# Transformer layer: windowed attention, gated recurrence, cross-attention and gated feed-forward

A Trainium2 kernel in Tile, and a series of changes to it. Each change is traced through the code, then its result is given.

The kernel runs one layer over 2048 tokens, with the columns of the input projection kept in the DRAM buffer `z_d`. The first 1024 tokens are projected by `in_block`, for most column pairs with a seven-product block scheme, and the second 1024 by `in_cols`. In the projections, matmul operands are split into a high and a low half, and three products per pair accumulate into one PSUM bank. The generators `swa` and `hgrn` then load 128-token slices of `z_d` (up to 256 tokens for the keys) through `self.load` for windowed attention and for a recurrence with state `W`. Tile pools with a fixed `bufs` per tag hold the buffers; the framework orders engines and DMAs from the recorded accesses, and `behind` adds extra queue order on four engines.

## The inputs

The reference program's inputs, by name, type and shape:

~~~text
x: float32 [1, 2048, 1024]
mem: float32 [1, 256, 1024]
w_in: float32 [1, 1024, 2816]
sinks: float32 [1, 8]
hgrn_lb: float32 [2, 512]
hgrn_onorm: float32 [1, 128]
w_out: float32 [1, 1024, 1024]
g_mix_pre: float32 [1, 1024]
g_mix_post: float32 [1, 1024]
g_mem: float32 [1, 1024]
g_x_pre: float32 [1, 1024]
g_x_post: float32 [1, 1024]
wq_x: float32 [1, 1024, 1024]
wk_x: float32 [1, 1024, 1024]
wv_x: float32 [1, 1024, 1024]
wo_x: float32 [1, 1024, 1024]
g_ffn_pre: float32 [1, 1024]
g_ffn_post: float32 [1, 1024]
w_gate: float32 [1, 1024, 2816]
w_up: float32 [1, 1024, 2816]
w_down: float32 [1, 2816, 1024]
~~~

## The kernel

This version passes the check below. Parts that the changes do not touch are left out, as marked.

~~~python
import contextlib
import itertools
import numpy as np
import concourse.bacc as _bacc
import concourse.bass as bass
import concourse.tile as tile
from concourse import bass_utils, mybir
from concourse.masks import make_identity
F32 = mybir.dt.float32
F32R = mybir.dt.float32r
I32 = mybir.dt.int32
AF = mybir.ActivationFunctionType
ALU = mybir.AluOpType
AX = mybir.AxisListType
P = 128
T = 2048
D = 1024
M = 256
DIN = 2816
DFF = 2816
KT = D // P
NFF = DFF // P
NB = 2
TB = T // NB
NPB = TB // P
NT = T // P
EPS = 1e-6
BIG = 1e30
C_KA, C_VA, C_QH, C_FH, C_IH, C_GH = 512, 640, 768, 1280, 1792, 2304
def f32(ap):
    return ap.bitcast(F32)
def tc_pool(tc, name):
    return tc.tile_pool(name=name, bufs=2, space=bass.MemoryType.PSUM, reuse_waits="tile")
FOUR = {k: (k, 2) for k in "gtsh"}
MOST = dict(g=("m", 6), t=("m", 6), s=("s", 2), h=("s", 2))
class Layer:
    def __init__(self, tc, I, out):
        self.tc = tc
        self.nc = tc.nc
        self.I = I
        self.out = out
    def small(self, role, w=1):
        self._n += 1
        return self.sm.tile([P, w], F32, tag=role, name=f"{role}_{self._n}")
    def io_tile(self, tag):
        self._n += 1
        return self.io.tile([P, D], F32, tag=tag, name=f"{tag}_{self._n}", bufs=3 if tag == "x" else 2)
    def banks(self, at, name, **bufs):
        self.psum = at.enter_context(tc_pool(self.tc, name))
        self.kinds = bufs
    def bank(self, kind):
        self._n += 1
        tag, bufs = self.kinds[kind]
        return self.psum.tile([P, 512], F32, tag=tag, name=f"ps{tag}_{self._n}", bufs=bufs)
    def load(self, dst, src):
        self.nc.sync.dma_start(dst, src)
    def store(self, dst, src):
        self.nc.sync.dma_start(dst, src)
    def store_late(self, dst, src):
        self.nc.gpsimd.dma_start(dst, src)
    def put(self, dst, src):
        self.nc.scalar.dma_start(dst, src)
    def gain_tile(self):
        self._n += 1
        return self.gp.tile([P, D], F32, tag="g", name=f"g_{self._n}")
    def extra_tile(self):
        self._n += 1
        return self.st_pool.tile([P, D], F32, tag="extra", name=f"extra_{self._n}", bufs=1)
    def gain(self, ap):
        g = self.gain_tile()
        self.load(g, ap[0:1, :].broadcast_to([P, D]))
        return g
# ... lines 73 to 96 left out
    def transpose_split(self, u, hi_of, lo_of, kinds="sh"):
        nc = self.nc
        for q in range(2):
            ps = self.bank(kinds[q])
            for j in range(4):
                k = 4 * q + j
                nc.tensor.transpose(ps[:, j * P:(j + 1) * P], u[:, k * P:(k + 1) * P], self.ident)
            pv = ps.rearrange("p (j t) -> p j t", j=4)
            nc.scalar.activation(hi_of(q), pv, AF.Copy)
            nc.vector.tensor_tensor(lo_of(q), pv, f32(hi_of(q)), ALU.subtract)
    def raw_tile(self):
        self._n += 1
        return self.wp.tile([P, D], F32, tag="raw", name=f"raw_{self._n}", bufs=3)
    def split_tiles(self):
        self._n += 1
        hi = self.wp.tile([P, D], F32R, tag="hi", name=f"whi_{self._n}", bufs=3)
        lo = self.wp.tile([P, D], F32R, tag="lo", name=f"wlo_{self._n}", bufs=3)
        return hi, lo
    def split(self, raw, hi, lo, engine="P"):
        nc = self.nc
        if engine == "A":
            nc.scalar.activation(hi, raw, AF.Copy)
        else:
            nc.gpsimd.tensor_scalar(hi, raw, 1.0, 1.0, ALU.mult, ALU.mult)
        nc.vector.tensor_tensor(lo, raw, f32(hi), ALU.subtract)
    def wcols(self, w, c, engine="P"):
        raw = self.raw_tile()
        self.load(raw, w[c])
        hi, lo = self.split_tiles()
        self.split(raw, hi, lo, engine)
        return (hi.rearrange("p (k c) -> p k c", k=KT), lo.rearrange("p (k c) -> p k c", k=KT))
    def mm3(self, ps, pairs, part=None):
        nc = self.nc
        n = len(pairs)
        for i, ((ah, al), (bh, bl)) in enumerate(pairs):
            if part is not None and i * 2 // n != part:
                continue
            nc.tensor.matmul(ps, ah, bh, start=(i == 0), stop=False)
            nc.tensor.matmul(ps, ah, bl, start=False, stop=False)
            nc.tensor.matmul(ps, al, bh, start=False, stop=(i == n - 1))
    def run(self):
# ... lines 138 to 151 left out
        with (
            tc.tile_pool(name="cst", bufs=1) as self.cst,
            tc.tile_pool(name="sm", bufs=3, **kw) as self.sm,
            tc.tile_pool(name="edge", bufs=1, side="right") as edge,
        ):
            self.consts()
            for pool in (self.cst, edge):
                nc.gpsimd.memset(pool.tile([P, 24], F32, name="pad"), 0.0)
            with (
                tc.tile_pool(name="gp", bufs=1, **kw) as self.gp,
                tc.tile_pool(name="big", bufs=4, **kw) as self.big,
            ):
                self.mix()
    def mix(self):
        tc, I = self.tc, self.I
        kw = dict(reuse_waits="tile")
        with contextlib.ExitStack() as left:
            def pool(name, at, **k):
                return at.enter_context(tc.tile_pool(name=name, bufs=1, **k, **kw))
            self.mc = pool("mc", left)
            self.r_x = self.cst.tile([P, NT], F32, name="r_x")
            with (
                tc.tile_pool(name="t1", bufs=3, **kw) as self.ts,
                tc.tile_pool(name="t2", bufs=3, **kw) as self.tb,
                tc.tile_pool(name="s1", bufs=2, side="right", **kw) as self.st_pool,
                contextlib.ExitStack() as at,
            ):
                self.banks(at, "ps1", **MOST)
                self.raws, self.parts, self.sums = 3, 3, 3
                u = self.in_first()
            self.banks(left, "ps2", **FOUR)
            self.hg = pool("hg", left)
            self.wp = pool("wp", left)
            self.io = pool("io", left)
            with tc.tile_pool(name="sw", bufs=1, side="right", **kw) as self.sw:
                self.zero_tiles()
                swa = self.swa(range(NPB), "st")
                hgrn = self.hgrn(range(NPB), "h")
                cols = self.in_proj(1, u)
                for _ in range(2):
# ... lines 192 to 196 left out
                for _ in hgrn:
                    pass
                jobs = self.jobs()
                sums = self.w_sums()
                swa = self.swa(range(NPB, NT), "sth")
                for i, _ in enumerate(swa):
                    next(cols)
# ... lines 204 to 212 left out
            with tc.tile_pool(name="xp", bufs=1, side="right", **kw) as self.xp:
# ... lines 214 to 224 left out
            with (
                tc.tile_pool(name="t3", bufs=3, **kw) as self.ts,
                tc.tile_pool(name="t4", bufs=3, **kw) as self.tb,
                tc.tile_pool(name="s3", bufs=2, side="right", **kw) as self.st_pool,
                contextlib.ExitStack() as at,
            ):
                self.banks(at, "ps3", **MOST)
                self.raws, self.parts, self.sums = 6, 4, 5
                for _ in phases:
                    pass
    def consts(self):
        nc = self.nc
        self.ident = self.cst.tile([P, P], F32, name="ident")
        make_identity(nc, self.ident)
        self.mhalf = self.cst.tile([P, 8], F32, name="mhalf")
        nc.vector.memset(self.mhalf, -0.5)
    def fold_cross(self):
        nc, ph = self.nc, self.xp
        gx = ph.tile([P, KT], F32, name="gx")
        self.load(gx, self.I["g_x_pre"].rearrange("r (k p) -> p (r k)", p=P))
        nc.vector.tensor_scalar_mul(gx, gx, float(M) ** -0.5)
        g = self.gain(self.I["g_mem"])
        mT = [ph.tile([P, KT, M], F32R, name=f"mT{i}") for i in range(2)]
        raw_tile, split_tiles = self.raw_tile, self.split_tiles
        def projected(w):
            dst = [ph.tile([P, KT, M], F32R, tag=f"kv{i}", name=f"kv{i}_{self._n}") for i in range(2)]
            for j in range(KT):
                wh, wl = self.wcols(w, j, "A")
                ps = self.bank("sh"[j % 2])[:, :M]
                for part in range(2):
                    if part:
                        yield dst
                    self.mm3(ps, [((wh[:, k, :], wl[:, k, :]), (mT[0][:, k, :], mT[1][:, k, :])) for k in range(KT)],
                             part)
                nc.scalar.activation(dst[0][:, j, :], ps, AF.Copy)
                nc.vector.tensor_tensor(dst[1][:, j, :], ps, f32(dst[0][:, j, :]), ALU.subtract)
                yield dst
# ... lines 262 to 270 left out
        for d in (0, 4, 1, 5, 2, 6, 3, 7):
# ... lines 272 to 288 left out
            a, b = [ph.tile([P, D], F32, tag="qs", name=f"qs{d}_{i}", bufs=2) for i in range(2)]
# ... lines 290 to 298 left out
        for h in range(4):
            banks = [[self.bank(k) for k in "sh"] for _ in range(2)]
            for i in range(2):
                j = 2 * h + i
                raw = raw_tile()
                self.load(raw, self.I["wo_x"][j * P:(j + 1) * P, :])
                wh, wl = split_tiles()
                self.split(raw, wh, wl, "A")
                for mt in range(2):
                    ms = slice(mt * P, (mt + 1) * P)
                    ah, al = vT[0][:, j, ms], vT[1][:, j, ms]
                    for q in range(2):
                        sl = slice(q * 512, (q + 1) * 512)
                        nc.tensor.matmul(banks[mt][q], ah, wh[:, sl], start=(i == 0), stop=False)
                        nc.tensor.matmul(banks[mt][q], ah, wl[:, sl], start=False, stop=False)
                        nc.tensor.matmul(banks[mt][q], al, wh[:, sl], start=False, stop=(i == 1))
                if i == 0:
                    yield
            for mt in range(2):
                o = self.io_tile("xz"[mt])
                nc.scalar.activation(o[:, 0:512], banks[mt][0], AF.Copy)
                nc.vector.tensor_copy(o[:, 512:D], banks[mt][1])
                self.store(self.vo_d[(2 * h + mt) * P:(2 * h + mt + 1) * P, :], o)
            yield
    def mix_consts(self):
        nc, ph = self.nc, self.mc
        I = self.I
        lb = ph.tile([P, 2, 4], F32, name="lb")
        self.load(lb, I["hgrn_lb"].rearrange("r (h p) -> p r h", p=P))
        d = self.small("mc", 4)
        nc.gpsimd.tensor_tensor(d, lb[:, 0, :], lb[:, 1, :], ALU.subtract)
        t = self.small("mc", 4)
        nc.scalar.activation(t, d, AF.Tanh, scale=0.5)
        self.fa = ph.tile([P, 4], F32, name="fa")
        self.fb = ph.tile([P, 4], F32, name="fb")
        nc.vector.tensor_scalar(self.fa, t, 0.25, 0.75, ALU.mult, ALU.add)
        nc.vector.tensor_scalar(self.fb, t, -0.25, 0.25, ALU.mult, ALU.add)
        self.sink = ph.tile([P, 8], F32, name="sink")
        self.load(self.sink, I["sinks"][0:1, :].broadcast_to([P, 8]))
        self.nsink = ph.tile([P, 8], F32, name="nsink")
        nc.vector.tensor_scalar_mul(self.nsink, self.sink, -1.0)
        on = ph.tile([P, 1], F32, name="on_raw")
        self.load(on, I["hgrn_onorm"].rearrange("r p -> p r"))
        self.onorm = ph.tile([P, 1], F32, name="onorm")
        nc.vector.tensor_scalar_mul(self.onorm, on, 0.5)
        self.reset = ph.tile([P, 8, 64], F32, name="reset")
        nc.vector.memset(self.reset, 1.0)
        nc.vector.memset(self.reset[:, :, 0:1], 0.0)
        self.dl = ph.tile([P, 4, T // 64 + 1], F32, name="dl")
        nc.vector.memset(self.dl[:, :, 0:1], 0.0)
        self.G = ph.tile([P, NT, 4, 2], F32, name="G")
        self.G1 = ph.tile([P, NT, 4], F32, name="G1")
    def zero_tiles(self):
        nc, ph = self.nc, self.hg
        self.wmask = self.sw.tile([P, M], F32, name="wmask")
        nc.vector.memset(self.wmask, 0.0)
        nc.vector.memset(self.wmask[0:64, 192:256], BIG)
        nc.vector.memset(self.wmask[64:128, 0:64], BIG)
        cm = self.io.tile([P, P], F32, tag="u", name="cm", bufs=2)
        nc.vector.memset(cm, 1.0)
        nc.gpsimd.affine_select(cm, cm, [[1, P]], ALU.is_ge, 0.0, base=0, channel_multiplier=-1)
        nc.vector.memset(cm[0:64, 64:128], 0.0)
        self.cmask = ph.tile([P, P], I32, name="cmask")
        nc.vector.tensor_copy(self.cmask, cm)
        self.atz = []
        for i in range(2):
            a = ph.tile([P, 4, P], F32, name=f"atz{i}")
            nc.gpsimd.memset(a, 0.0)
            self.atz.append(a)
        self.vst_prev = None
        self.W = ph.tile([P, 4, P], F32, tag="W", name="W0", bufs=3)
        nc.gpsimd.memset(self.W, 0.0)
    ORDER = [(4, 5), (0, 1), (2, 3)] + [p for h in range(4) for p in ((10 + h, 6 + h), (14 + 2 * h, 15 + 2 * h))]
    def pair_tile(self):
        self._n += 1
        return self.st_pool.tile([P, 2, D], F32, tag="pair", name=f"pair_{self._n}", bufs=6)
    def xr_tile(self):
        self._n += 1
        return self.st_pool.tile([P, D], F32, tag="xr", name=f"xr_{self._n}", bufs=1)
    def normed(self, x, junk):
        nc = self.nc
        ss = self.small("n_s")
        nc.scalar.activation(junk, x, AF.Square, accum_out=ss)
        r = self.rstd([ss], D, "n")
        nc.vector.scalar_tensor_tensor(x, x, r, self.g_mix, ALU.mult, ALU.mult)
    def in_first(self):
        nc, I = self.nc, self.I
        self.r_u = self.mc.tile([P, NT], F32, name="r_u")
        g_t = self.mc.tile([P, KT], F32, name="g_t")
# ... lines 388 to 392 left out
        def tile():
            return self.pair_tile().rearrange("p a d -> p (a d)").rearrange("p (k t) -> p k t", k=4)
        def x_load(q, s):
            for k in range(4):
                self.load(raw[q, s][:, k, :], I["x_t"][2 * s + q, :, k, :])
        def first(q, s):
            t = T[key[q, s]]
            for k in range(4):
                g = g_t[:, 4 * q + k:4 * q + k + 1]
                nc.scalar.activation(t[:, 0, k, :], raw[q, s][:, k, :], AF.Copy, scale=g)
                nc.vector.scalar_tensor_tensor(t[:, 1, k, :], raw[q, s][:, k, :], g, f32(t[:, 0, k, :]),
                                               ALU.mult, ALU.subtract)
        def rows(s):
            stage.append(self.tb.tile([P, 4, D], F32, tag="T", name=f"x0_{s}", bufs=3))
            for i in range(4):
                self.load(stage[s][:, i, :], I["x"][(4 * s + i) * P:(4 * s + i + 1) * P, :])
# ... lines 409 to 417 left out
        def spread(b, s):
            ps = self.bank("sh"[s])
            with self.behind():
                for i in range(4):
                    n = NPB * b + 4 * s + i
                    nc.tensor.transpose(ps[:, i * P:(i + 1) * P], self.r_u[:, n:n + 1].broadcast_to([P, P]), self.ident)
            return ps
# ... lines 425 to 439 left out
        for s in range(2):
            for q in range(2):
                raw[q, s] = tile()
                self._n += 1
                T[key[q, s]] = self.big.tile([P, 2, 4, 512], F32R, tag="big", name=f"u0_{q}{s}")
        def fetch():
            for s in range(2):
                for q in range(2):
                    second[q, s] = tile()
                    self.load(second[q, s], I["x_t"][4 + 2 * s + q])
                    yield
# ... lines 451 to 460 left out
        def parted():
            for n in (1, 3, 2, 0):
# ... lines 463 to 466 left out
                t = self.big.tile([P, 2, 4, 512], F32R, tag="big", name=f"u1_{q}{s}")
# ... lines 468 to 476 left out
        def of(i, j, a, n):
            return raw[i, j][:, a:a + n, :]
# ... lines 479 to 496 left out
    def in_block(self, ca, cb, beside, get, between):
        nc, w = self.nc, self.I["w_in"]
        z, bare = [], []
        def load(t, j):
            for i, c in enumerate((ca, cb)):
                if between and i and not j:
                    between()
                self.load(t[:, i, :], w[c, :, j * 512:(j + 1) * 512])
        def stream(kind):
            for _ in range(2):
                next(iter(get), None)
            return self.streamed(load, 4, kind, tiled=True)
        def out(i, j, a, b):
# ... lines 510 to 532 left out
            else:
                self._n += 1
                t = self.st_pool.tile([P, 512], F32, tag="part", name=f"th_{self._n}", bufs=self.parts)
                nc.scalar.activation(t, a, AF.Tanh, scale=0.5)
                nc.vector.scalar_tensor_tensor(zs, t, 1.0, a, ALU.add, ALU.mult)
        def after():
            def rows(n):
                t = self.xr_tile()
                with self.behind():
                    self.load(t, self.I["x"][TB + n * P:TB + (n + 1) * P, :])
                return t
            while self.r_bc is None:
                yield
            if bare[0]:
                for i in range(2):
                    with self.behind():
                        nc.gpsimd.tensor_tensor(z[0][:, i, :], z[0][:, i, :], self.r_bc, ALU.mult)
            t = rows(beside[0]) if beside else None
            c0 = ca * P
            if C_FH <= c0 < C_IH:
                h = (c0 - C_FH) // P
                if h < 3:
                    e = self.pair_tile()
                    e1, e2 = e[:, 0, :], e[:, 1, :]
                else:
                    e1, e2 = self.gain_tile(), self.xr_tile()
                yield from self.decays(0, h, z[0][:, 0, :], e1, e2)
                for j in range(2):
                    sl = slice(j * 512, (j + 1) * 512)
                    nc.vector.scalar_tensor_tensor(z[0][:, 1, sl], z[0][:, 1, sl], -0.5 * float(P) ** -0.5,
                                                   e1[:, sl], ALU.mult, ALU.mult)
            for i, c in enumerate((ca, cb)):
                (self.store if c < 18 else self.store_late)(self.z_d[c * P:(c + 1) * P, 0:TB], z[0][:, i, :])
            for _ in range(1 if C_FH <= c0 < C_IH else 3):
                yield
            for n in beside:
# ... lines 569 to 572 left out
                ss = self.small("n_s")
                with self.behind():
                    nc.scalar.activation(t, t, AF.Square, accum_out=ss)
                self.rstd([ss], D, "n", self.r_u[:, NPB + n:NPB + n + 1])
                yield
        return stream, out, after, None
    def in_proj(self, b, u):
        order = [c for p in self.ORDER for c in p]
        e1 = None
        for cols in [order[:2]] + [[c] for c in order[2:]]:
            e1 = self.in_cols(b, u, cols, e1)
            yield
    def in_cols(self, b, u, cols, e1):
        nc = self.nc
        w = []
        for c in cols:
            w.append(self.wcols(self.I["w_in"], c))
        z = [self.io_tile("z") for _ in cols]
        for s in range(TB // 512):
            sl = slice(s * 512, (s + 1) * 512)
            for i, c in enumerate(cols):
                c0 = c * P
                ps = self.bank("g")
                self.mm3(ps, [((w[i][0][:, k, :], w[i][1][:, k, :]), u[s][k]) for k in range(KT)])
                zs = z[i][:, sl]
                if c0 < C_QH or C_IH <= c0 < C_GH:
                    nc.scalar.activation(zs, ps, AF.Copy)
                else:
                    nc.scalar.activation(zs, ps, AF.Tanh, scale=0.5)
                    if C_FH <= c0 < C_IH:
                        h = (c0 - C_FH) // P
                        nc.gpsimd.tensor_scalar(zs, zs, self.fb[:, h:h + 1], self.fa[:, h:h + 1], ALU.mult, ALU.add)
                    else:
                        nc.vector.scalar_tensor_tensor(zs, zs, 1.0, ps, ALU.add, ALU.mult)
                        if c0 < C_FH:
                            nc.vector.scalar_tensor_tensor(zs, zs, -0.5 * float(P) ** -0.5, e1[:, sl],
                                                           ALU.mult, ALU.mult)
        for i, c in enumerate(cols):
            c0 = c * P
            if C_FH <= c0 < C_IH:
                e1 = self.io_tile("x")
                for _ in self.decays(b, (c0 - C_FH) // P, z[i], e1, self.io_tile("u")):
                    pass
            self.store(self.z_d[c0:c0 + P, b * TB:(b + 1) * TB], z[i])
        return e1
    def decays(self, b, h, f, e1, e2):
        nc = self.nc
        NCB = TB // 64
        yield
        nc.scalar.activation(e1, f, AF.Ln)
        yield
        for s in range(TB // 512):
            sl = slice(s * 512, (s + 1) * 512)
            nc.vector.tensor_tensor_scan(e2[:, sl], self.reset.rearrange("p a b -> p (a b)"), e1[:, sl], 0.0,
                                         ALU.mult, ALU.add)
        b16 = e2.rearrange("p (c t) -> p c t", t=64)
        mid = self.small("d_mid", NCB)
        nc.gpsimd.tensor_scalar(mid, b16[:, :, 31], 1.0, 1.0, ALU.mult, ALU.mult)
        (nc.gpsimd if b else nc.vector).tensor_tensor(b16, b16, mid.unsqueeze(2).broadcast_to([P, NCB, 64]),
                                                      ALU.subtract)
        nc.gpsimd.tensor_scalar(self.dl[:, h, b * NCB + 1:(b + 1) * NCB + 1], b16[:, :, 63], 1.0, 1.0,
                                ALU.mult, ALU.mult)
        gs = self.small("d_g", NCB)
        nc.gpsimd.tensor_tensor(gs, mid, self.dl[:, h, b * NCB:(b + 1) * NCB], ALU.add)
        yield
        g2 = gs.rearrange("p (n c) -> p n c", c=2)
        nc.scalar.activation(self.G1[:, b * NPB:(b + 1) * NPB, h], g2[:, :, 1], AF.Exp)
        nc.gpsimd.tensor_tensor(g2[:, :, 1], g2[:, :, 0], g2[:, :, 1], ALU.add)
        nc.scalar.activation(e1, e2, AF.Exp)
        yield
        nc.scalar.activation(e2, e2, AF.Exp, scale=-1.0)
        nc.scalar.activation(self.G[:, b * NPB:(b + 1) * NPB, h, :], g2, AF.Exp)
        yield
        nc.vector.scalar_tensor_tensor(f, f, 1.0, e2, ALU.subtract, ALU.mult)
    def swa_front(self, n, kinds):
        nc, ph = self.nc, self.sw
        t0 = n * P
        z = self.z_d
        nk = 2 if n else 1
        kinds = itertools.cycle(kinds)
        qs = []
        for g in range(2):
            qd = ph.tile([P, 4, P], F32, tag="qd", name=f"qd{n}_{g}")
# ... lines 656 to 658 left out
            q = ph.tile([P, 4, P], F32R, tag="qs", name=f"qs{n}_{g}", bufs=2)
# ... lines 660 to 662 left out
        kr = ph.tile([P, 2, M], F32, tag="kr", name=f"kr{n}")
        kl = ph.tile([P, 2, M], F32R, tag="kl", name=f"kl{n}")
        kh = ph.tile([P, 2, M], F32R, tag="kh", name=f"kh{n}")
# ... lines 666 to 670 left out
        vr = ph.tile([P, P], F32, tag="vr", name=f"vr{n}")
# ... lines 672 to 674 left out
        vst = ph.tile([P, 2, P], F32R, tag="vst", name=f"vst{n}", bufs=3)
# ... lines 676 to 681 left out
        S = []
        for g in range(2):
            mn = self.small("w_mn", 4)
            den = self.small("w_den", 4)
            for i2 in range(2):
                s = ph.tile([P, 2, M], F32, tag="S", name=f"S{n}_{g}{i2}", bufs=6)
# ... lines 688 to 713 left out
    def swa_back(self, n, kinds, S, vs):
# ... lines 715 to 718 left out
        ys = (ph.tile([P, 4, P], F32, tag="ys", name=f"ys{n}") if n < NT - 1 else
              self.io_tile("x")[:, 0:512].rearrange("p (h t) -> p h t", h=4))
        for g in range(2):
            t = []
            for kb in range(nk):
# ... lines 724 to 727 left out
                th = ph.tile([P, 512], F32R, tag="pth", name=f"pth{n}_{g}{kb}", bufs=3)
                tl = ph.tile([P, 512], F32R, tag="ptl", name=f"ptl{n}_{g}{kb}", bufs=2)
# ... lines 730 to 741 left out
    def hgrn_front(self, n, kinds, f):
        nc, ph = self.nc, self.hg
        t0 = n * P
        z = self.z_d
        kinds = itertools.cycle(kinds)
        def get(t, c):
            self.load(t, z[c:c + 512, t0:t0 + P].rearrange("(h p) t -> p h t", p=P))
            return t
        def new(tag, bufs=1, w=P):
            return ph.tile([P, 4, w], F32, tag=tag, name=f"{tag}{n}", bufs=bufs)
        def c8(ap):
            return ap.rearrange("p h (c t) -> p (h c) t", t=64)
        k1 = get(new("k1", 2), C_FH)
        qq = new("qq", 2, 192)
        q1 = get(qq[:, :, 0:P], C_QH)
        v = get(new("v"), C_IH)
        g1 = self.G1[:, n, :].unsqueeze(2).broadcast_to([P, 4, 64])
        nc.gpsimd.tensor_tensor(qq[:, :, P:192], qq[:, :, 64:P], g1, ALU.mult)
        at = self.atz[n % 2]
        for i in range(2):
            ps = self.bank(next(kinds))[:, 0:384].rearrange("p (h t) -> p h t", h=2)
            hs = slice(2 * i, 2 * i + 2)
            for r in range(2):
                nc.tensor.matmul(ps[:, r, :], k1[:, 2 * i + r, :], qq[:, 2 * i + r, :], start=True, stop=True)
            nc.vector.copy_predicated(at[:, hs, :], self.cmask.unsqueeze(1).broadcast_to([P, 2, P]), ps[:, :, 0:P])
            nc.scalar.activation(at[0:64, hs, 64:P], ps[0:64, :, P:192], AF.Copy)
        yield
        q6 = new("q6", 2)
        nc.gpsimd.tensor_tensor(q6.rearrange("p h (c t) -> p h c t", t=64), q1.rearrange("p h (c t) -> p h c t", t=64),
                                self.G[:, n, :, :].unsqueeze(3).broadcast_to([P, 4, 2, 64]), ALU.mult)
        nc.gpsimd.tensor_tensor(k1[:, :, 0:64], k1[:, :, 0:64], g1, ALU.mult)
        ps = self.bank(next(kinds))
        for h in range(4):
            nc.tensor.transpose(ps[:, h * P:(h + 1) * P], k1[:, h, :], self.ident)
        kt = new("kt")
        nc.scalar.activation(kt, ps.rearrange("p (h t) -> p h t", h=4), AF.Copy)
        ps = self.bank(next(kinds))
        for h in range(4):
            nc.tensor.transpose(ps[:, h * P:(h + 1) * P], v[:, h, :], self.ident)
        vt = new("vt", 2)
        nc.scalar.activation(vt, ps.rearrange("p (h t) -> p h t", h=4), AF.Copy)
        f[n] = q6, at, kt, vt
        yield
    def hgrn_state(self, n, kinds, kt, vt):
        nc, ph = self.nc, self.hg
        prev = self.W
        W = self.W = ph.tile([P, 4, P], F32, tag="W", name=f"W{n}", bufs=3)
        ps = self.bank(kinds[0])
        for h in range(4):
            nc.tensor.matmul(ps[:, h * P:(h + 1) * P], kt[:, h, :], vt[:, h, :], start=True, stop=True)
        nc.gpsimd.tensor_tensor(W, prev, self.G[:, n, :, 1].unsqueeze(2).broadcast_to([P, 4, P]), ALU.mult)
        nc.vector.tensor_tensor(W, ps.rearrange("p (h t) -> p h t", h=4), W, ALU.add)
        return prev
    def hgrn_out(self, n, kinds, q6, at, vt, W):
        nc, ph = self.nc, self.hg
        sg = ph.tile([P, 4, P], F32, tag="sg", name=f"sg{n}")
        self.load(sg, self.z_d[C_GH:C_GH + 512, n * P:(n + 1) * P].rearrange("(h p) t -> p h t", p=P))
        ps = self.bank(kinds[-1])
        for h in range(4):
            hs = slice(h * P, (h + 1) * P)
            nc.tensor.matmul(ps[:, hs], at[:, h, :], vt[:, h, :], start=True, stop=False)
            nc.tensor.matmul(ps[:, hs], q6[:, h, :], W[:, h, :], start=False, stop=True)
        ss = self.small("h_ss", 4)
        on = ph.tile([P, 4, P], F32, tag="on", name=f"on{n}")
        for h in range(4):
# ... lines 807 to 814 left out
    def hgrn_last(self, n, kinds, on, sg):
        nc = self.nc
        ps = self.bank(kinds[0])
        for h in range(4):
            nc.tensor.transpose(ps[:, h * P:(h + 1) * P], on[:, h, :], self.ident)
        nc.vector.scalar_tensor_tensor(sg, ps.rearrange("p (h t) -> p h t", h=4), self.onorm[:, 0:1], sg,
                                       ALU.mult, ALU.mult)
        self.store(self.y_d[n, :, 4:8], sg)
    def hgrn(self, pairs, kinds):
        f, o = {}, {}
        for n in itertools.chain(pairs, (None, None)):
            if f:
                m, (q6, at, kt, vt) = f.popitem()
                W = self.hgrn_state(m, kinds, kt, vt)
# ... lines 829 to 839 left out
    def swa(self, pairs, kinds):
        last = None
        for n in itertools.chain(pairs, (None,)):
            cur = None if n is None else (n, kinds) + self.swa_front(n, kinds)
            if last is not None:
                self.swa_back(*last)
            last = cur
            yield
    STEPS = {"o": (1, 5, 6, 3, 7, 2, 4), "s": (1, 2, 5, 6, 7, 3, 4), "d": (1, 2, 5, 6, 7, 3, 4), "p": (1, 2, 8, 3), "q": (1, 2, 8, 3)}
    TAKES = {"o": (1,) * 7, "s": (1,) * 7, "d": (1,) * 7, "p": (2, 2, 0, 0), "q": (4, 0, 0, 0)}
    BLOCK = {1: (0, 0), 8: (0, 1), 2: (1, 0), 3: (1, 1)}
    def split2(self, raw, hi, lo, engine):
        if engine == "A":
            self.nc.scalar.activation(hi, raw, AF.Copy)
        else:
            self.nc.gpsimd.tensor_scalar(hi, raw, 1.0, 1.0, ALU.mult, ALU.mult)
        self.nc.vector.tensor_tensor(lo, raw, f32(hi), ALU.subtract)
    CHAIN = (5, 7, 6, 4)
    def resident(self, get, nk, key, dst, keep, sums):
        nc = self.nc
        halves = [(0, (nk + 1) // 2), ((nk + 1) // 2, nk)]
# ... lines 861 to 872 left out
        def split(a, b, t, o):
            if o is not None:
                nc.vector.tensor_tensor(t, t, o, ALU.add if key == 6 else ALU.subtract)
            self.split2(t, dst[:, 0, a:b], dst[:, 1, a:b], "A")
        src = []
        for a, b in halves:
# ... lines 879 to 882 left out
            yield lambda a=a, b=b, t=t, o=o: split(a, b, t, o)
    def combined(self, get, nk, dst):
        nc = self.nc
        halves = [(0, (nk + 1) // 2), ((nk + 1) // 2, nk)]
        for a, b in halves:
            def made(key, t, o, op):
                with self.behind():
                    nc.vector.tensor_tensor(t, t, o, op)
                self.store(dst[self.CHAIN.index(key), :, a * 512:b * 512], t.rearrange("p k d -> p (k d)"))
            for x, y, key in (((0, 1), (0, 0), 5), ((1, 1), (0, 1), 7), (None, (0, 0), 6), (None, (1, 0), 4)):
                if x:
                    t = get(0, *x, a, b - a)
                o = get(1, *y, a, b - a)
                for _ in range(3):
                    yield
                if key == 4:
                    made(4, o, t, ALU.subtract)
                else:
                    made(key, t, o, ALU.add if key == 6 else ALU.subtract)
                yield
    @contextlib.contextmanager
    def behind(self):
        with contextlib.ExitStack() as at:
            for e in (mybir.EngineType.Activation, mybir.EngineType.DVE, mybir.EngineType.PE, mybir.EngineType.SP):
                if self.last.get(e) is not None:
                    at.enter_context(self.tc.issue_after(self.last[e]))
            yield
    def mark(self):
        traced = self.nc.cur_bb.bb.instructions
        self.last = {}
        for e in (mybir.EngineType.Activation, mybir.EngineType.DVE, mybir.EngineType.PE, mybir.EngineType.SP):
            self.last[e] = next((i for i in reversed(traced) if i.engine == e), None)
    def streamed(self, load, nk, kind, engine=None, tiled=False):
        nc = self.nc
        raw = []
        for j in range(2):
            self._n += 1
            t = self.ts.tile([P, 4, 256], F32, tag="raw", name=f"sraw_{self._n}", bufs=self.raws)
            if tiled:
                t = t.rearrange("p k c -> p (k c)").rearrange("p (i d) -> p i d", i=2)
                load(t, j)
                raw.append([t[:, i, :].rearrange("p (k c) -> p k c", c=P) for i in range(2)])
            else:
                t = t[:, :nk, :]
# ... lines 927 to 930 left out
        def made(src, e):
            self._n += 1
            t = self.ts.tile([P, 2, 4, P], F32R, tag="S", name=f"S_{self._n}", bufs=5)[:, :, :nk, :]
            self.split2(src, t[:, 0], t[:, 1], engine or e)
            return t
        def combine(a, b, op):
            self._n += 1
            t = self.st_pool.tile([P, 4, P], F32, tag="sum", name=f"sum_{self._n}", bufs=self.sums)[:, :nk, :]
            nc.vector.tensor_tensor(t, a, b, op)
            return t
# ... lines 941 to 958 left out
        yield made(a22, "P")
    def products(self, ps, pairs, first, last):
        nc = self.nc
        kw = dict(skip_group_check=True)
# ... lines 963 to 970 left out
    def seven(self, S, T, nk, out, addend, kind):
# ... lines 972 to 975 left out
        def copy(ps, i, j):
            self._n += 1
            t = self.st_pool.tile([P, 512], F32, tag="part", name=f"part_{self._n}", bufs=self.parts)
            if addend is None:
                nc.scalar.activation(t, ps, AF.Copy)
            else:
                nc.vector.tensor_tensor(t, ps, addend(i, j), ALU.add)
            return t
# ... lines 984 to 1041 left out
    def phases(self, jobs, first, prologue=None):
        groups = []
        for n, job in enumerate(jobs):
            i = 0
            while i < len(job[2]):
                members = (i, i + 1) if job[2][i][0] == "d" else (i,)
                groups.append((n, members))
                i += len(members)
        steps, takes = [], []
        for n, members in groups:
            kind = jobs[n][2][members[0]][0]
            for p, c in zip(self.STEPS[kind], self.TAKES[kind]):
                for i in members:
                    steps.append((n, i, p))
                    takes.append(c)
        uses = {}
        for g, (n, i, p) in enumerate(steps):
            key = (n, p, i > len(jobs[n][2]) // 2 if p == 8 and not first else 0)
            uses.setdefault(key, []).append(g)
        queue = sorted(uses, key=lambda k: (uses[k][0] - (5 if k[1] == 7 and jobs[k[0]][3] is None else
                                                          6 if k[1] == 3 and first else 0), k))
        slots = [("A", -2, i) for i in range(4)] + [("B", -1, i) for i in range(3)]
        T, keep = {}, [{} for _ in jobs]
        current, left = [None], {}
        pending = []
        if first:
            for i, p in enumerate(first):
                k = (0, p, False)
                queue.remove(k)
                T[k] = first[p]
                left[k] = 0
                slots[i] = ("A", uses[k][-1], i)
        def fetch(n, tile):
            def get(i, j, a, c):
                t = tile().rearrange("p (k d) -> p k d", d=512)[:, :c]
                if j is None:
                    self.load(t.rearrange("p k d -> p (k d)"), jobs[n][3][self.CHAIN.index(i), :, a * 512:(a + c) * 512])
                else:
                    jobs[n][0](t, i, j, a, c)
                return t
            return jobs[n][0] if first else get
        def lag(k):
            return 2 if k[1] in self.BLOCK or jobs[k[0]][3] is not None else 0
        def split(g):
            if pending and pending[0][0] <= g:
                _, k, f = pending.pop(0)
                f()
                left[k] -= 1
                return True
            return False
        def half(g, tile):
            if current[0] is None:
# ... lines 1094 to 1102 left out
                dst = (self.big if free[0] == "A" else self.tb).tile(
# ... lines 1104 to 1124 left out
        streams, ready, made = {}, {}, [0]
        def stream(at):
            if at < len(groups):
                n, members = groups[at]
# ... lines 1129 to 1135 left out
        def upto(g):
            while made[0] < min(g + 1, len(steps)):
                n, i, _ = steps[made[0]]
                for _ in range(takes[made[0]]):
                    ready[n, i].append(next(streams[n, i]))
                made[0] += 1
# ... lines 1142 to 1196 left out
    def store_transposed(self, dst, n, tv):
        self.store(dst[:, :, n * P:(n + 1) * P].rearrange("k p t -> p k t"), tv)
    def jobs(self):
        I = self.I
        def w_out(t, i, j, k0, n):
            if i:
                weights(I["w_out"], 0, 4)(t, i, j, k0, n)
                return
            for s in range(2):
                r = 256 * s + 64 * k0
                self.load(t[64 * s:64 * s + 64], I["w_out"][r:r + 64 * n, j * 512:(j + 1) * 512]
                          .rearrange("(k p) d -> p k d", p=64))
        def weights(src, r0, nk):
            return lambda t, i, j, k0, n: self.load(
                t, src[r0 + (i * nk + k0) * P:r0 + (i * nk + k0 + n) * P, j * 512:(j + 1) * 512]
                .rearrange("(k p) d -> p k d", p=P))
        def ffn_u(b):
            return lambda t, i, j, k0, n: self.load(
                t, self.u_d[4 * i + k0:4 * i + k0 + n, :, b * TB + j * 512:b * TB + (j + 1) * 512]
                .rearrange("k p t -> p k t"))
        def kinds(blocks, first="dd", last="dd"):
            middle = "s" * (len(blocks) - len(first) - len(last))
            return [(k,) + b for k, b in zip(first + middle + last, blocks)]
        def sums(name, src, nk, *tiles):
            dst = self.tc.dram_tile([4, P, nk * 512], F32, name=name)
            def get(which, i, j, k0, n):
                t = (tiles or (self.extra_tile, self.gain_tile))[which]().rearrange("p (k d) -> p k d", d=512)[:, :n]
                src(t, i, j, k0, n)
                return t
            return dst, lambda: self.combined(get, nk, dst)
        def in_turn(*what):
            return lambda: itertools.chain.from_iterable(w() for w in what)
# ... lines 1229 to 1251 left out
    def row_tile(self):
        self._n += 1
        return self.st_pool.tile([P, D], F32, tag="row", name=f"row_{self._n}", bufs=9)
    def rows_of(self, src, n):
        t = self.row_tile()
        self.load(t, src[n * P:(n + 1) * P, :])
        return t
    def tokens(self, src, n):
        return lambda kind: self.streamed(lambda t, j: self.load(
            t, src[n:n + 2, :, 4 * j:4 * j + 4].rearrange("i p k t -> p i (k t)")), 4, kind, tiled=True)
    def mean_square(self, a, to):
        self._n += 1
        junk = self.st_pool.tile([P, 512], F32, tag="part", name=f"junk_{self._n}", bufs=self.parts)
        self.nc.scalar.activation(junk, a, AF.Square, scale=float(D) ** -0.5, accum_out=to)
    def mean_squares(self, y, i, ss):
        for q in range(2):
            self.mean_square(y[:, q * 512:(q + 1) * 512], ss[:, 2 * i + q:2 * i + q + 1])
# ... lines 1269 to 1278 left out
    def squared(self, d, a, b, to):
        nc = self.nc
        if b is not None:
            nc.vector.tensor_tensor(d, a, b, ALU.add)
        else:
            nc.scalar.activation(d, a, AF.Copy)
        self.mean_square(d, to)
    def add(self, d, src, n):
        self.nc.gpsimd.dma_start(d, src[n * P:(n + 1) * P, :], accum_op=ALU.add)
# ... lines 1288 to 1290 left out
        def out(i, j, a, b):
            if not y:
                ss.append(self.small("q_s", 4))
                if not n:
                    self.g_mix_post = self.gain(self.I["g_mix_post"])
            if i not in y:
                y[i] = self.row_tile()
            self.squared(y[i][:, j * 512:(j + 1) * 512], a, b, ss[0][:, 2 * i + j:2 * i + j + 1])
# ... lines 1299 to 1426 left out
        def stream(w):
            return lambda kind: self.streamed(lambda t, j: self.load(
                t, w[f:f + 2, :, j * 512:(j + 1) * 512].rearrange("i p d -> p i d")), 4, kind, "A", tiled=True)
# ... lines 1430 to 1447 left out
        def nothing():
            return iter(())
# ... lines 1450 to 1465 left out
        def part(i, j):
            return y[i][:, j * 512:(j + 1) * 512]
# ... lines 1468 to 1520 left out
NAMES = ("x", "mem", "w_in", "sinks", "hgrn_lb", "hgrn_onorm", "w_out", "g_mix_pre", "g_mix_post", "g_mem",
         "g_x_pre", "g_x_post", "wq_x", "wk_x", "wv_x", "wo_x", "g_ffn_pre", "g_ffn_post", "w_gate", "w_up",
         "w_down")
TILED = ("w_in", "wq_x", "wk_x", "wv_x", "w_gate", "w_up")
FLAT = ("x", "mem", "w_in", "w_out", "wq_x", "wk_x", "wv_x", "wo_x", "w_gate", "w_up", "w_down")
def tiled(w):
    return np.ascontiguousarray(w.reshape(KT, P, -1, P).transpose(2, 1, 0, 3)).reshape(-1, P, D)
def kernel(**inputs):
# ... lines 1529 to 1537 left out
    I = {k: nc.dram_tensor(f"in_{k}_dram", v.shape, mybir.dt.from_np(v.dtype), kind="ExternalInput").ap()
         for k, v in host.items()}
    out = nc.dram_tensor("out_0_dram", (T, D), F32, kind="ExternalOutput").ap()
# ... lines 1541 to 1545 left out
~~~

## The check

Each version is built for the chip and then run in the instruction-level simulator with its race detector on. The run must end, and the outputs must be finite and agree with the reference within bounds. A version can fail by a data race (a PSUM bank conflict among them), a semaphore race, a deadlock, NaN or inf, wrong values, a read of memory that it has not written, or a refusal by the build. The simulator fills memory that was never written with NaN and refuses most reads of bytes that still belong to an earlier tile. Tile gives a tile its slot at its first write; tiles of one tag take their slots in the order in which the code first writes them, while other ready work may be reordered; a deadlock over slots is found when the kernel is built.

## Change 1, to the kernel above

This one passes the check and is taken as given; a later change starts from it.

~~~diff
--- before.py
+++ after.py
@@ -789,6 +789,9 @@
         ps = self.bank(kinds[0])
         for h in range(4):
             nc.tensor.matmul(ps[:, h * P:(h + 1) * P], kt[:, h, :], vt[:, h, :], start=True, stop=True)
+        if prev is None:
+            nc.vector.tensor_copy(W, ps.rearrange("p (h t) -> p h t", h=4))
+            return prev
         nc.gpsimd.tensor_tensor(W, prev, self.G[:, n, :, 1].unsqueeze(2).broadcast_to([P, 4, P]), ALU.mult)
         nc.vector.tensor_tensor(W, ps.rearrange("p (h t) -> p h t", h=4), W, ALU.add)
         return prev
@@ -799,8 +802,9 @@
         ps = self.bank(kinds[-1])
         for h in range(4):
             hs = slice(h * P, (h + 1) * P)
-            nc.tensor.matmul(ps[:, hs], at[:, h, :], vt[:, h, :], start=True, stop=False)
-            nc.tensor.matmul(ps[:, hs], q6[:, h, :], W[:, h, :], start=False, stop=True)
+            nc.tensor.matmul(ps[:, hs], at[:, h, :], vt[:, h, :], start=True, stop=W is None)
+            if W is not None:
+                nc.tensor.matmul(ps[:, hs], q6[:, h, :], W[:, h, :], start=False, stop=True)
         ss = self.small("h_ss", 4)
         on = ph.tile([P, 4, P], F32, tag="on", name=f"on{n}")
         for h in range(4):
~~~

## Change 2, to the kernel above

~~~diff
--- before.py
+++ after.py
@@ -562,7 +562,7 @@
                     nc.vector.scalar_tensor_tensor(z[0][:, 1, sl], z[0][:, 1, sl], -0.5 * float(P) ** -0.5,
                                                    e1[:, sl], ALU.mult, ALU.mult)
             for i, c in enumerate((ca, cb)):
-                (self.store if c < 18 else self.store_late)(self.z_d[c * P:(c + 1) * P, 0:TB], z[0][:, i, :])
+                (self.store if c < 18 and ca != 13 else self.store_late)(self.z_d[c * P:(c + 1) * P, 0:TB], z[0][:, i, :])
             for _ in range(1 if C_FH <= c0 < C_IH else 3):
                 yield
             for n in beside:
@@ -593,7 +593,11 @@
             for i, c in enumerate(cols):
                 c0 = c * P
                 ps = self.bank("g")
-                self.mm3(ps, [((w[i][0][:, k, :], w[i][1][:, k, :]), u[s][k]) for k in range(KT)])
+                for k in range(KT):
+                    nc.tensor.matmul(ps, w[i][0][:, k, :], u[s][k][0], start=(k == 0), stop=False)
+                    nc.tensor.matmul(ps, w[i][0][:, k, :], u[s][k][1], start=False, stop=False)
+                for k in range(KT):
+                    nc.tensor.matmul(ps, w[i][1][:, k, :], u[s][k][0], start=False, stop=(k == KT - 1))
                 zs = z[i][:, sl]
                 if c0 < C_QH or C_IH <= c0 < C_GH:
                     nc.scalar.activation(zs, ps, AF.Copy)
~~~

The change sends the `z_d` stores of the block with `ca` equal to 13 through `store_late`, and in `in_cols` moves the matmuls on the low weight halves after all those on the high halves. Two things are to be checked: whether every later load of those `z_d` rows waits for the store on the other queue, and whether `ps` receives all three products per `k` in one accumulation group.

In `ORDER` the pair that starts with 13 is (13, 9), so the block writes `z_d` rows 1664 to 1791 and 1152 to 1279, columns 0 to 1023, now through `nc.gpsimd.dma_start`. `hgrn_front` reads them with `get(..., C_FH)` and `get(..., C_QH)` on the sync queue. The Trainium skill (DMA: Bandwidth & Descriptors) says that one queue does not order a DMA behind an earlier one whose bytes it reads; the completion semaphore does. The framework places that wait from the accesses to `z_d`, as it already does for columns from 18 on, which go through `store_late` and return in `self.load(sg, ...)`. The store is issued on the Pool queue, which is not among the four engines of `behind`, so it gets no edge from there, and the data it waits for are the writes into `z[0]`.

In `in_cols`, `mm3` unpacked `u[s][k]` as `(bh, bl)`, so index 0 is the high half. The first loop issues 16 matmuls, high weights on both halves; the second issues 8, low weights on the high half. These are the same 24 products. Only the first has `start`, only the second loop's one at `k` = 7 has `stop`, and `ps` is a whole bank of 512 fp32. Only the order of summation changes.

Verdict: it passes the check.

Result: the version passed the check.

## Change 3, on top of change 1

This one passes the check and is taken as given; later changes start from it.

~~~diff
--- before.py
+++ after.py
@@ -106,7 +106,7 @@
             nc.vector.tensor_tensor(lo_of(q), pv, f32(hi_of(q)), ALU.subtract)
     def raw_tile(self):
         self._n += 1
-        return self.wp.tile([P, D], F32, tag="raw", name=f"raw_{self._n}", bufs=3)
+        return self.wr.tile([P, D], F32, tag="raw", name=f"raw_{self._n}", bufs=3)
     def split_tiles(self):
         self._n += 1
         hi = self.wp.tile([P, D], F32R, tag="hi", name=f"whi_{self._n}", bufs=3)
@@ -181,6 +181,7 @@
                 u = self.in_first()
             self.banks(left, "ps2", **FOUR)
             self.hg = pool("hg", left)
+            self.wr = pool("wr", left)
             self.wp = pool("wp", left)
             self.io = pool("io", left)
             with tc.tile_pool(name="sw", bufs=1, side="right", **kw) as self.sw:
@@ -243,7 +244,8 @@
         gx = ph.tile([P, KT], F32, name="gx")
         self.load(gx, self.I["g_x_pre"].rearrange("r (k p) -> p (r k)", p=P))
         nc.vector.tensor_scalar_mul(gx, gx, float(M) ** -0.5)
-        g = self.gain(self.I["g_mem"])
+        with self.behind():
+            g = self.gain(self.I["g_mem"])
         mT = [ph.tile([P, KT, M], F32R, name=f"mT{i}") for i in range(2)]
         raw_tile, split_tiles = self.raw_tile, self.split_tiles
         def projected(w):
@@ -318,7 +320,7 @@
                 o = self.io_tile("xz"[mt])
                 nc.scalar.activation(o[:, 0:512], banks[mt][0], AF.Copy)
                 nc.vector.tensor_copy(o[:, 512:D], banks[mt][1])
-                self.store(self.vo_d[(2 * h + mt) * P:(2 * h + mt + 1) * P, :], o)
+                self.store_late(self.vo_d[(2 * h + mt) * P:(2 * h + mt + 1) * P, :], o)
             yield
     def mix_consts(self):
         nc, ph = self.nc, self.mc
@@ -348,6 +350,7 @@
         nc.vector.memset(self.dl[:, :, 0:1], 0.0)
         self.G = ph.tile([P, NT, 4, 2], F32, name="G")
         self.G1 = ph.tile([P, NT, 4], F32, name="G1")
+        self.cmask = ph.tile([P, P], I32, name="cmask")
     def zero_tiles(self):
         nc, ph = self.nc, self.hg
         self.wmask = self.sw.tile([P, M], F32, name="wmask")
@@ -358,16 +361,10 @@
         nc.vector.memset(cm, 1.0)
         nc.gpsimd.affine_select(cm, cm, [[1, P]], ALU.is_ge, 0.0, base=0, channel_multiplier=-1)
         nc.vector.memset(cm[0:64, 64:128], 0.0)
-        self.cmask = ph.tile([P, P], I32, name="cmask")
         nc.vector.tensor_copy(self.cmask, cm)
-        self.atz = []
-        for i in range(2):
-            a = ph.tile([P, 4, P], F32, name=f"atz{i}")
-            nc.gpsimd.memset(a, 0.0)
-            self.atz.append(a)
+        self.atz = [ph.tile([P, 4, P], F32, name=f"atz{i}") for i in range(2)]
         self.vst_prev = None
-        self.W = ph.tile([P, 4, P], F32, tag="W", name="W0", bufs=3)
-        nc.gpsimd.memset(self.W, 0.0)
+        self.W = None
     ORDER = [(4, 5), (0, 1), (2, 3)] + [p for h in range(4) for p in ((10 + h, 6 + h), (14 + 2 * h, 15 + 2 * h))]
     def pair_tile(self):
         self._n += 1
@@ -618,6 +615,7 @@
     def decays(self, b, h, f, e1, e2):
         nc = self.nc
         NCB = TB // 64
+        at = contextlib.nullcontext if b else lambda: self.behind(last)
         yield
         nc.scalar.activation(e1, f, AF.Ln)
         yield
@@ -634,11 +632,14 @@
                                 ALU.mult, ALU.mult)
         gs = self.small("d_g", NCB)
         nc.gpsimd.tensor_tensor(gs, mid, self.dl[:, h, b * NCB:(b + 1) * NCB], ALU.add)
+        last = self.last
         yield
         g2 = gs.rearrange("p (n c) -> p n c", c=2)
-        nc.scalar.activation(self.G1[:, b * NPB:(b + 1) * NPB, h], g2[:, :, 1], AF.Exp)
+        with at():
+            nc.scalar.activation(self.G1[:, b * NPB:(b + 1) * NPB, h], g2[:, :, 1], AF.Exp)
         nc.gpsimd.tensor_tensor(g2[:, :, 1], g2[:, :, 0], g2[:, :, 1], ALU.add)
-        nc.scalar.activation(e1, e2, AF.Exp)
+        with at():
+            nc.scalar.activation(e1, e2, AF.Exp)
         yield
         nc.scalar.activation(e2, e2, AF.Exp, scale=-1.0)
         nc.scalar.activation(self.G[:, b * NPB:(b + 1) * NPB, h, :], g2, AF.Exp)
@@ -758,6 +759,9 @@
         g1 = self.G1[:, n, :].unsqueeze(2).broadcast_to([P, 4, 64])
         nc.gpsimd.tensor_tensor(qq[:, :, P:192], qq[:, :, 64:P], g1, ALU.mult)
         at = self.atz[n % 2]
+        if n < 2:
+            with self.tc.issue_after(nc.cur_bb.bb.instructions[-1]):
+                nc.gpsimd.memset(at, 0.0)
         for i in range(2):
             ps = self.bank(next(kinds))[:, 0:384].rearrange("p (h t) -> p h t", h=2)
             hs = slice(2 * i, 2 * i + 2)
@@ -905,11 +909,12 @@
                     made(key, t, o, ALU.add if key == 6 else ALU.subtract)
                 yield
     @contextlib.contextmanager
-    def behind(self):
+    def behind(self, last=None):
+        last = self.last if last is None else last
         with contextlib.ExitStack() as at:
             for e in (mybir.EngineType.Activation, mybir.EngineType.DVE, mybir.EngineType.PE, mybir.EngineType.SP):
-                if self.last.get(e) is not None:
-                    at.enter_context(self.tc.issue_after(self.last[e]))
+                if last.get(e) is not None:
+                    at.enter_context(self.tc.issue_after(last[e]))
             yield
     def mark(self):
         traced = self.nc.cur_bb.bb.instructions
@@ -1062,7 +1067,7 @@
         for g, (n, i, p) in enumerate(steps):
             key = (n, p, i > len(jobs[n][2]) // 2 if p == 8 and not first else 0)
             uses.setdefault(key, []).append(g)
-        queue = sorted(uses, key=lambda k: (uses[k][0] - (5 if k[1] == 7 and jobs[k[0]][3] is None else
+        queue = sorted(uses, key=lambda k: (uses[k][0] - (3.5 if k[1] == 7 and jobs[k[0]][3] is None else
                                                           6 if k[1] == 3 and first else 0), k))
         slots = [("A", -2, i) for i in range(4)] + [("B", -1, i) for i in range(3)]
         T, keep = {}, [{} for _ in jobs]
~~~

## Change 4, on top of change 3

~~~diff
--- before.py
+++ after.py
@@ -559,7 +559,7 @@
                     nc.vector.scalar_tensor_tensor(z[0][:, 1, sl], z[0][:, 1, sl], -0.5 * float(P) ** -0.5,
                                                    e1[:, sl], ALU.mult, ALU.mult)
             for i, c in enumerate((ca, cb)):
-                (self.store if c < 18 else self.store_late)(self.z_d[c * P:(c + 1) * P, 0:TB], z[0][:, i, :])
+                (self.store if c < 18 and ca != 13 else self.store_late)(self.z_d[c * P:(c + 1) * P, 0:TB], z[0][:, i, :])
             for _ in range(1 if C_FH <= c0 < C_IH else 3):
                 yield
             for n in beside:
@@ -590,7 +590,11 @@
             for i, c in enumerate(cols):
                 c0 = c * P
                 ps = self.bank("g")
-                self.mm3(ps, [((w[i][0][:, k, :], w[i][1][:, k, :]), u[s][k]) for k in range(KT)])
+                for k in range(KT):
+                    nc.tensor.matmul(ps, w[i][0][:, k, :], u[s][k][0], start=(k == 0), stop=False)
+                    nc.tensor.matmul(ps, w[i][0][:, k, :], u[s][k][1], start=False, stop=False)
+                for k in range(KT):
+                    nc.tensor.matmul(ps, w[i][1][:, k, :], u[s][k][0], start=False, stop=(k == KT - 1))
                 zs = z[i][:, sl]
                 if c0 < C_QH or C_IH <= c0 < C_GH:
                     nc.scalar.activation(zs, ps, AF.Copy)
@@ -615,7 +619,6 @@
     def decays(self, b, h, f, e1, e2):
         nc = self.nc
         NCB = TB // 64
-        at = contextlib.nullcontext if b else lambda: self.behind(last)
         yield
         nc.scalar.activation(e1, f, AF.Ln)
         yield
@@ -632,14 +635,11 @@
                                 ALU.mult, ALU.mult)
         gs = self.small("d_g", NCB)
         nc.gpsimd.tensor_tensor(gs, mid, self.dl[:, h, b * NCB:(b + 1) * NCB], ALU.add)
-        last = self.last
         yield
         g2 = gs.rearrange("p (n c) -> p n c", c=2)
-        with at():
-            nc.scalar.activation(self.G1[:, b * NPB:(b + 1) * NPB, h], g2[:, :, 1], AF.Exp)
+        nc.scalar.activation(self.G1[:, b * NPB:(b + 1) * NPB, h], g2[:, :, 1], AF.Exp)
         nc.gpsimd.tensor_tensor(g2[:, :, 1], g2[:, :, 0], g2[:, :, 1], ALU.add)
-        with at():
-            nc.scalar.activation(e1, e2, AF.Exp)
+        nc.scalar.activation(e1, e2, AF.Exp)
         yield
         nc.scalar.activation(e2, e2, AF.Exp, scale=-1.0)
         nc.scalar.activation(self.G[:, b * NPB:(b + 1) * NPB, h, :], g2, AF.Exp)
~~~

The change removes the ordering of activations from `decays`, sends the `z_d` stores of the block with `ca` equal to 13 through `store_late`, and regroups the matmuls of `in_cols`. Two things are to be checked: whether the activations of `decays` can be scheduled without that ordering and still leave every slot obtainable, and whether `ps` in `in_cols` still sums all three products within one start and stop.

The removed `with at():` blocks held two activations of `decays`, and all that `behind` added to them was an `issue_after` edge to a marked Activation instruction. Data order does not come from those edges: `nc.scalar.activation(e1, e2, AF.Exp)` still waits for the scan and the subtraction that write `e2`, and the Pool add into `g2[:, :, 1]` still waits for the `G1` `Exp` that reads it. No tile is created in these lines, `e1` has its slot since the `Ln`, and `G1` is the one tile of its name, so each tag keeps its order of first writes. Every wait of these lines that remains stood in the version it starts from, which builds, and taking edges away cannot close a circle. The stores of columns 13 and 9 go to the Pool queue with no such edge; they need only the finished `z[0]`, and the recorded accesses to `z_d` order the later loads.

In `in_cols` the first loop issues 8 × 2 = 16 matmuls and the second 8, the same 24 products as `mm3`. `start` is true once, at the first matmul, and `stop` once, at `k` = `KT - 1` of the second loop. Both loops address one `ps`, a full 2 KiB bank that no other group shares.

Verdict: it passes the check.

Result: the version passed the check.

## Change 5, on top of change 3

~~~diff
--- before.py
+++ after.py
@@ -559,7 +559,7 @@
                     nc.vector.scalar_tensor_tensor(z[0][:, 1, sl], z[0][:, 1, sl], -0.5 * float(P) ** -0.5,
                                                    e1[:, sl], ALU.mult, ALU.mult)
             for i, c in enumerate((ca, cb)):
-                (self.store if c < 18 else self.store_late)(self.z_d[c * P:(c + 1) * P, 0:TB], z[0][:, i, :])
+                (self.store if c < 18 and ca != 13 else self.store_late)(self.z_d[c * P:(c + 1) * P, 0:TB], z[0][:, i, :])
             for _ in range(1 if C_FH <= c0 < C_IH else 3):
                 yield
             for n in beside:
@@ -590,7 +590,11 @@
             for i, c in enumerate(cols):
                 c0 = c * P
                 ps = self.bank("g")
-                self.mm3(ps, [((w[i][0][:, k, :], w[i][1][:, k, :]), u[s][k]) for k in range(KT)])
+                for k in range(KT):
+                    nc.tensor.matmul(ps, w[i][0][:, k, :], u[s][k][0], start=(k == 0), stop=False)
+                    nc.tensor.matmul(ps, w[i][0][:, k, :], u[s][k][1], start=False, stop=False)
+                for k in range(KT):
+                    nc.tensor.matmul(ps, w[i][1][:, k, :], u[s][k][0], start=False, stop=(k == KT - 1))
                 zs = z[i][:, sl]
                 if c0 < C_QH or C_IH <= c0 < C_GH:
                     nc.scalar.activation(zs, ps, AF.Copy)
@@ -759,9 +763,6 @@
         g1 = self.G1[:, n, :].unsqueeze(2).broadcast_to([P, 4, 64])
         nc.gpsimd.tensor_tensor(qq[:, :, P:192], qq[:, :, 64:P], g1, ALU.mult)
         at = self.atz[n % 2]
-        if n < 2:
-            with self.tc.issue_after(nc.cur_bb.bb.instructions[-1]):
-                nc.gpsimd.memset(at, 0.0)
         for i in range(2):
             ps = self.bank(next(kinds))[:, 0:384].rearrange("p (h t) -> p h t", h=2)
             hs = slice(2 * i, 2 * i + 2)
~~~

The change removes the `atz` memsets from `hgrn_front`, sends the `z_d` stores of the block with `ca` equal to 13 through `store_late`, and regroups the matmuls of `in_cols`. Two things are to be checked: whether `ps` in `in_cols` receives all three products in one accumulation group, and whether every element of `atz` that the matmul in `hgrn_out` reads has been written with its proper value.

In `in_cols` the two loops issue 16 and 8 matmuls into one `ps`, with `start` only on the first and `stop` only at `k` = `KT - 1` of the second. All three products per `k` fall in one group, so this place holds.

`zero_tiles` only creates the two `atz` tiles, and with the memset gone `hgrn_front` writes them twice per half. `copy_predicated` writes where `cmask` is nonzero. `affine_select` keeps column j of row p for j ≥ p, and the memset of `cm[0:64, 64:128]` removes one quarter, leaving 2 × 2080 = 4160 elements per head. The activation writes `at[0:64, hs, 64:P]`, 4096 more. Of 16384 elements, the 8128 with j < p are never written.

`hgrn_out` passes the whole `at[:, h, :]` as the stationary operand. Pair 0 uses `atz0`, in the `hg` pool, entered after `t1` closed and, like `t1`, next after `mc` on the left side, so that it lies over bytes where `streamed` put its `raw` tiles. The matmul thus reads bytes of an earlier tile. On a chip those leftovers would replace the causal zeros and spoil the sums.

Verdict: it reads memory that it has not written, or goes out of bounds.

Result: the version read memory that it had not written, or went out of bounds.

~~~text
RuntimeError: Attempt to read data for sbuf tensor atz0_2022 (id: 269) accessed memory that's potentially conflicting with
  - sraw_232_1663 (line 930, 
~~~
